# A change to a kernel

A Trainium2 kernel in raw Bass for eight cores. Each change is traced through the code before it is run; then its result is given, and at the end why.

## The inputs

From the reference program:

~~~python
D_MODEL = 1024
BATCH = 4
SEQ = 4096
DEPTH = 2
DEC_BATCH = 128
DEC_SEQ = 8
PAST_LEN = 8192
PAGE_SIZE = 128
N_HEADS = 16
N_KV_HEADS = 2
HEAD_DIM = 64
GROUP = N_HEADS // N_KV_HEADS
ATTN_WIDTH = N_HEADS * HEAD_DIM
KV_WIDTH = N_KV_HEADS * HEAD_DIM
CONV_DIM = D_MODEL
CONV_GROUPS = 16
CONV_WIDTH = 3
WINDOW = 128
BLOCK = 128
N_BUCKETS = 32
MAX_DISTANCE = 128
D_FF = 4 * D_MODEL
N_BRANCH = 2
N_MOD = 6
RMS_EPS = 1e-6
NEG_INF = -1e30
PROJ_COLS = 3 * CONV_DIM + ATTN_WIDTH + 2 * KV_WIDTH + N_BRANCH * D_MODEL
SPLITS = (CONV_DIM, 2 * CONV_DIM, 3 * CONV_DIM, 3 * CONV_DIM + ATTN_WIDTH,
          3 * CONV_DIM + ATTN_WIDTH + KV_WIDTH, 3 * CONV_DIM + ATTN_WIDTH + 2 * KV_WIDTH)
kernel_name = "hybrid_conv_swa_sink_decoder_step"
def setup_inputs(seed: int = 0) -> dict:
    key = jax.random.key(seed)
    ks = jax.random.split(key, 26)
    def nrm(k, shape, scale):
        return jax.random.normal(k, shape, jnp.float32) * scale
    buf = min(WINDOW, PAST_LEN)
    return {
        "x_prompt": nrm(ks[0], (BATCH, SEQ, D_MODEL), 1.0),
        "x_sample": nrm(ks[1], (DEC_BATCH, DEC_SEQ, D_MODEL), 1.0),
        "c_prompt": nrm(ks[2], (BATCH, D_MODEL), 1.0),
        "c_sample": nrm(ks[3], (DEC_BATCH, D_MODEL), 1.0),
        "state_conv": nrm(ks[4], (DEPTH, DEC_BATCH, CONV_WIDTH - 1, CONV_DIM), 1.0),
        "cache_k": nrm(ks[5], (DEPTH, DEC_BATCH, buf, N_KV_HEADS, HEAD_DIM), 1.0),
        "cache_v": nrm(ks[6], (DEPTH, DEC_BATCH, buf, N_KV_HEADS, HEAD_DIM), 1.0),
        "w_ada": nrm(ks[7], (DEPTH, D_MODEL, N_MOD * D_MODEL), 0.3 * D_MODEL ** -0.5),
        "b_ada": nrm(ks[8], (DEPTH, N_MOD * D_MODEL), 0.02),
        "g_pre1": 1.0 + nrm(ks[9], (DEPTH, D_MODEL), 0.05),
        "w_in": nrm(ks[10], (DEPTH, D_MODEL, PROJ_COLS), D_MODEL ** -0.5),
        "conv_w": nrm(ks[11], (DEPTH, CONV_WIDTH, CONV_DIM), CONV_WIDTH ** -0.5),
        "w_br_conv": nrm(ks[12], (DEPTH, CONV_DIM, D_MODEL), CONV_DIM ** -0.5),
        "w_br_attn": nrm(ks[13], (DEPTH, ATTN_WIDTH, D_MODEL), ATTN_WIDTH ** -0.5),
        "w_o": nrm(ks[14], (DEPTH, D_MODEL, D_MODEL), D_MODEL ** -0.5),
        "sinks": nrm(ks[15], (DEPTH, N_HEADS), 0.5),
        "g_post1": 1.0 + nrm(ks[16], (DEPTH, D_MODEL), 0.05),
        "g_pre2": 1.0 + nrm(ks[17], (DEPTH, D_MODEL), 0.05),
        "w_ff1": nrm(ks[18], (DEPTH, D_MODEL, D_FF), D_MODEL ** -0.5),
        "w_ff2": nrm(ks[19], (DEPTH, D_FF, D_MODEL), D_FF ** -0.5),
        "g_post2": 1.0 + nrm(ks[20], (DEPTH, D_MODEL), 0.05),
        "rel_table": nrm(ks[21], (N_BUCKETS, N_HEADS), 0.5),
    }
~~~

## The kernel

This version passes the check below. Parts that the changes do not touch are left out, as marked.

~~~python
import math
from contextlib import ExitStack
import numpy as np
import concourse.bass as bass
import concourse.mybir as mybir
from concourse.bass_utils import run_bass_kernel_spmd
F32 = mybir.dt.float32
BF16 = mybir.dt.bfloat16
AF = mybir.ActivationFunctionType
ALU = mybir.AluOpType
NCORES = 8
D = 1024
NCH = 8
DEPTH = 2
NPB = 18
NSEQ = 16
PROJ = 6400
DFF = 4096
EPS = 1e-6
WCOLS = 256
def _rel_bucket_np(dist):
    n = np.maximum(dist, 0)
    max_exact = 16
    nf = np.maximum(n, 1).astype(np.float32)
    large = max_exact + (np.log(nf / np.float32(max_exact)) / np.float32(math.log(128 / max_exact))
                         * np.float32(32 - max_exact)).astype(np.int32)
    large = np.minimum(large, 31)
    return np.where(n < max_exact, n, large)
def _frev():
    f = np.zeros((33, 383), np.float32)
    for y in range(383):
        dist = 255 - y
        if 0 <= dist < 128:
            f[int(_rel_bucket_np(np.array(dist))), y] = 1.0
        else:
            f[32, y] = 1.0
    return f
# ... lines 38 to 52 left out
def _attn_row_perm():
    rows = []
    for c in range(8):
        rows += list(range(c * 64, (c + 1) * 64))
        rows += list(range((8 + c) * 64, (9 + c) * 64))
    return np.array(rows)
class Signal:
    def __init__(self, sem, name, step, counted):
        self.sem, self.name, self.step = sem, name, step
        self.counted = counted
        self.n = 0
        self.at = {}
    def done(self, ins, *keys):
        ins.then_inc(self.sem, self.step)
        self.n += self.step
        for key in keys:
            assert key not in self.at, (self.name, key)
            self.at[key] = self.n
class Engine:
    def __init__(self, e):
        self.e = e
        self.passed = {}
    def wait_ge(self, sig, *key):
        if sig.counted is None:
            return
        v = sig.counted[key]
        if v > self.passed.get(sig.name, 0):
            self.passed[sig.name] = v
            self.e.wait_ge(sig.sem, v)
T = 384
NTILE = 6
NWSLOT = 11
PER_PASS = 69
W_CG, W_KV, W_Q, W_GATE, W_BG, W_BRC, W_BRA, W_WO, W_FF1, W_FF2 = 0, 8, 9, 13, 21, 25, 29, 33, 37, 53
PARTS = {"sc1": (0, 8, 0, "a"), "sh1": (1, 0, None, "b"), "ga1": (2, 16, 8, "g"),
         "sc2": (3, 32, 16, "a"), "sh2": (4, 24, None, "b"), "ga2": (5, 40, 24, "g")}
MODS = {(0, 1): (0, "ga1"), (0, 2): (0, "sc2"), (0, 3): (0, "sh2"), (0, 4): (0, "ga2"),
        (0, 5): (1, "sh1"), (0, 6): (1, "sc1"), (0, 7): (1, "ga1"), (0, 8): (1, "sc2"),
        (1, 1): (1, "sh2"), (1, 2): (1, "ga2")}
class Tile:
    def __init__(self, t):
        self.t, self.group, self.side = t, t // 2, t % 2
        self.has_s = t == NTILE - 1
        self.Tp = 256 if self.has_s else 384
        self.slot = 1 + 3 * self.side
    def lo(self, l):
        return 128 if self.t == 0 and l == 1 else 0
    def is_s(self, j):
        return self.has_s and j == 2
    def units(self, l):
        return [(j, quad) for j in range(self.lo(l) // 128, 3) for quad in range(2)]
TL = [Tile(t) for t in range(NTILE)]
def slice_of(kind, m):
    if kind in ("cg", "xc"):
        return W_CG + m, 0 if kind == "cg" else 1
    if kind in ("k", "v"):
        return W_KV, 0 if kind == "k" else 1
    first = {"q": W_Q, "gate": W_GATE, "bg": W_BG, "brc": W_BRC, "bra": W_BRA, "wo": W_WO, "ff1": W_FF1}[kind]
    return first + m // 2, m % 2
def following(t, l):
    if l + 1 < DEPTH:
        return t, l + 1
    return (t + 2, 0) if t + 2 < NTILE else None
def norm_chain(t, l, which, at):
    out = [(at["rms"], ("stat", which, t, l, 7)), (at["rms"], ("rms", which, t, l))]
    nxt = (t, l) if which == "post1" else following(t, l)
    pre = "pre2" if which == "post1" else "pre1"
    for c in range(NCH):
        out.append((at["res"][c], ("res", which, t, l, c)))
        if nxt and c > 1:
            out.append((at["res"][c], ("sq", pre) + nxt + (c - 2,)))
    if nxt:
        out += [(at["res"][7], ("sq", pre) + nxt + (6,)), (at["res"][7], ("sq", pre) + nxt + (7,))]
        out.append((at["pre"], ("rms", pre) + nxt))
        for c in range(NCH):
            out.append((at["nrm"][c], ("nrm", pre) + nxt + (c,)))
    return out
AT_WO = {"rms": 0, "res": (1, 2, 3, 4, 6, 8, 10, 12), "pre": 14, "nrm": (14, 14, 15, 15, 16, 16, 17, 17)}
AT_FF1 = {"rms": 1, "res": (3, 3, 4, 5, 6, 7, 8, 9), "pre": 12, "nrm": (12, 12, 12, 13, 14, 15, 16, 17)}
AT_FF2 = {"rms": 1, "res": (1, 1, 3, 3, 5, 5, 7, 7), "pre": 11, "nrm": (11, 11, 11, 13, 13, 13, 13, 13)}
AT_GATE = {"rms": 1, "res": (3, 3, 4, 5, 6, 7, 7, 8), "pre": 11, "nrm": (11, 11, 11, 12, 13, 14, 15, 16)}
def woven(units, extras):
    out, extras = [], list(extras)
    for end, steps in units:
        out += steps
        while extras and extras[0][0] <= end:
            out.append(extras.pop(0)[1])
    return out + [s for _, s in extras]
def dense_block(t, l, kinds, first=0):
    return [(first + i, [("dense", t, l, kind, m)]) for i, (kind, m) in enumerate(kinds)]
def head_block(t, l, kinds, first=0):
    four = tuple(kinds[:4])
    return [(first + 1, [("four", t, l, four, 0)]), (first + 3, [("four", t, l, four, 1)])] + dense_block(t, l, kinds[4:], first + 4)
def ff2_block(t, l, ms, first=0):
    out = []
    for i, m in enumerate(ms):
        out.append((first + 4 * i + 1, [("ff2", t, l, m, 0)] + ([("stat", "post2", t, l, m - 1)] if m else [])))
        out.append((first + 4 * i + 3, [("ff2", t, l, m, 1)]))
    return out
def conv_block(t, l):
    out = [("dense", t, l, "bg", 0)]
    for m in range(1, NCH):
        out += [("dense", t, l, "bg", m), ("conv", t, l, m - 1)]
    return out + [("conv", t, l, 7)] + [("dense", t, l, "brc", m) for m in range(NCH)]
def attention_events(a, b, l):
    units = [(t, l, n) for t in (a, b) for n in range(len(TL[t].units(l)))]
    def score(u, kb):
        return [("sc",) + u + (kb,), ("ex",) + u + (kb,), ("pr",) + u + (kb,)]
    events = [score(units[0], 0), score(units[0], 1)]
    for i, u in enumerate(units):
        if i + 1 < len(units):
            events.append(score(units[i + 1], 0))
        else:
            events.append([])
        events.append([("wd",) + u, ("fd",) + u, ("fo",) + u])
        if i + 1 < len(units):
            events.append(score(units[i + 1], 1))
    return events
def with_attention(work, events):
    cost = [{"conv": 3, "mod": 10, "carry": 0}.get(s[0], 8) for s in work]
    out, done, total, late = [], 0, sum(cost), []
    i = 0
    for s, w in zip(work, cost):
        out.append(s)
        out += late
        late = []
        done += w
        while i < len(events) and done * len(events) >= (i + 0.5) * total:
            out += events[i][:2]
            late += events[i][2:]
            i += 1
    return out + late + [x for e in events[i:] for x in e]
def make_plan():
    plan = [("sq", "pre1", 0, 0, c) for c in range(NCH)] + [("rms", "pre1", 0, 0)]
    plan += [("mod", 0, "sc1"), ("mod", 0, "sh1")]
    plan += [("nrm", "pre1", 0, 0, c) for c in range(NCH)]
    first_b = [(3, ("h_norm",))] + [(6 + c // 2, ("sq", "pre1", 1, 0, c)) for c in range(NCH)] + [(11, ("rms", "pre1", 1, 0))]
    first_b += [(11 + c // 2, ("nrm", "pre1", 1, 0, c)) for c in range(NCH)]
    cgxc = [(kind, m) for m in range(NCH) for kind in ("cg", "xc")]
    ff1 = [("ff1", m) for m in range(32)]
    for group in range(NTILE // 2):
        for l in range(DEPTH):
            a, b = 2 * group, 2 * group + 1
            def mods(n):
                return [("mod",) + MODS[l, n]] if group == 0 and (l, n) in MODS else []
            last = (group - 1, 1) if l == 0 else (group, 0)
            for t in (a, b):
                p = head_block(t, l, [("q", m) for m in range(6)])
                kv = [("dense", t, l, "k", 0), ("v", t, l)]
                if TL[t].has_s:
                    kv += [("kvout", l, 1), ("kvout", l, 2)]
                p += [(7, kv + ([("diag", group, l)] if t == b else []))] + dense_block(t, l, [("gate", m) for m in range(12)], 8)
                if t == 0 and l == 0:
                    p.append((19, [("h_kv",)]))
                extras = []
                if t == a:
                    extras = first_b if last[0] < 0 else norm_chain(2 * last[0] + 1, last[1], "post2", AT_GATE)
                plan += woven(p, extras)
            plan += mods(1)
            plan += [("dense", a, l, "q", m) for m in (6, 7)]
            work = [("dense", a, l) + s for s in cgxc] + ([("h_u",)] if a == 0 and l == 0 else []) + [("carry", a, l)]
            work += [("dense", b, l, "q", m) for m in (6, 7)] + [("dense", b, l) + s for s in cgxc] + [("carry", b, l)]
            work += mods(2) + conv_block(a, l) + conv_block(b, l) + mods(3)
            plan += with_attention(work, attention_events(a, b, l)) + [("kvcopy", group, l)]
            for t in (a, b):
                p = dense_block(t, l, [("gate", m) for m in range(12, 16)])
                p += dense_block(t, l, [("bra", m) for m in range(NCH)], 4)
                wo = head_block(t, l, [("wo", m) for m in range(NCH)], 12)
                wo[2][1].extend([("stat", "post1", t, l, m) for m in range(4)])
                for m in range(5, NCH):
                    wo[m - 2][1].append(("stat", "post1", t, l, m - 1))
                plan += woven(p + wo, norm_chain(a, l, "post1", AT_WO) if t == b else [])
            plan += mods(4)
            for t in (a, b):
                plan += woven(head_block(t, l, ff1[:20]), norm_chain(b, l, "post1", AT_FF1) if t == a else [])
            plan += mods(5)
            for t in (a, b):
                plan += woven(dense_block(t, l, ff1[20:]) + ff2_block(t, l, range(2), 12), [])
            plan += mods(6)
            for t in (a, b):
                plan += woven(ff2_block(t, l, range(2, 4)), [])
            plan += mods(7)
            for t in (a, b):
                plan += woven(ff2_block(t, l, range(4, 8)), norm_chain(a, l, "post2", AT_FF2) if t == b else [])
            plan += mods(8)
    b = NTILE - 1
    end = {"rms": 0, "res": (0,) * 8}
    return plan + [s for _, s in norm_chain(b, DEPTH - 1, "post2", end)]
PLAN = make_plan()
def weight_order():
    out, seen = [], set()
    def use(key):
        if key not in seen:
            seen.add(key)
            out.append(key)
    for s in PLAN:
        if s[0] == "mod":
# ... lines 250 to 259 left out
WORDER = weight_order()
WINDEX = {key: k for k, key in enumerate(WORDER)}
def emit(nc, counts):
    def din(name, shape):
        return nc.dram_tensor(name, list(shape), F32, kind="ExternalInput").ap()
    def dout(name, shape):
        return nc.dram_tensor(name, list(shape), F32, kind="ExternalOutput").ap()
# ... lines 267 to 285 left out
    kvp = dout("kvp", [DEPTH, 128, 256])
    kvsn = dout("kvsn", [DEPTH, 128, 256])
# ... lines 288 to 290 left out
    def sb(name, shape, dt):
        return es.enter_context(nc.sbuf_tensor(name, list(shape), dt))
    signals = {}
    def signal(name, step=1):
        s = Signal(es.enter_context(nc.semaphore(name)), name, step, None if counts is None else counts[name])
        signals[name] = s
        return s
    xT = [sb("xT%d" % s, [128, NCH, T], F32) for s in range(2)]
    hu = [sb("hu%d" % s, [128, NCH * T + NCH * (T + 2)], BF16) for s in range(2)]
    big = [sb("big%d" % s, [128, 32, T], BF16) for s in range(2)]
    sqr2 = sb("sqr2", [128, 4, T], BF16)
    sqr = [sqr2[:, 2 * s:2 * s + 2, :] for s in range(2)]
    tmpc = sqr2[:].rearrange("p a t -> p (a t)").bitcast(F32).rearrange("p (u t) -> p u t", u=2)
    rstd = [sb("rstd%d" % s, [128, T], F32) for s in range(2)]
    hb = [h[:, 0:NCH * T].rearrange("p (c t) -> p c t", c=NCH) for h in hu]
    u_p = [h[:, NCH * T:NCH * T + NCH * (T + 2)].rearrange("p (c t) -> p c t", c=NCH) for h in hu]
    mixed = [h[:, 0:2 * NCH * T].bitcast(F32).rearrange("p (c t) -> p c t", c=NCH) for h in hu]
    att = sb("att", [128, 5120], F32)
    expS = att[:, 0:2048].rearrange("p (k n) -> p k n", k=2)
    PT = att[:, 2048:4096].bitcast(BF16).rearrange("p (u k g c q) -> p u k g c q", u=2, k=2, g=2, c=4)
    rD = att[:, 4096:5120].rearrange("p (u c q) -> p u c q", u=2, c=4)
    xpre = att[:, 0:NCH * T].rearrange("p (c t) -> p c t", c=NCH)
    tmpn = att[:, 3072:4608].rearrange("p (u t) -> p u t", u=4)
    kvout = att[:, 4864:5120]
    bdmf = att[:, 0:128]
    identf = att[:, 128:256]
    frev = att[0:33, 256:639]
    relx = att[0:33, 639:655]
    frevb0 = att[0:33, 768:960].bitcast(BF16)[:, 0:382]
    frevb1 = att[0:33, 960:1152].bitcast(BF16)[:, 0:382]
    relh = att[0:33, 1152:1160].bitcast(BF16)
    rell = att[0:33, 1160:1168].bitcast(BF16)
    bflat = big[1].rearrange("p c t -> p (c t)")
    xh = bflat[:, 3072:5120].bitcast(F32).rearrange("p (c t) -> p c t", c=NCH)
    hh = bflat[:, 5120:6144].rearrange("p (c t) -> p c t", c=NCH)
    sqh = bflat[:, 6144:7168].rearrange("p (c t) -> p c t", c=NCH)
    rstdh = bflat[:, 7168:7424].bitcast(F32)
    cgh = bflat[:, 7424:7456].bitcast(F32).rearrange("p (c t) -> p c t", c=NCH)
    tmph = bflat[:, 7680:9728].bitcast(F32).rearrange("p (c t) -> p c t", c=NCH)
# ... lines 330 to 344 left out
    ones64 = sb("ones64", [128, 64], BF16)
    identb = sb("identb", [128, 128], BF16)
    bdm = sb("bdm", [128, 128], BF16)
    epsc = sb("epsc", [128, 1], F32)
    wslot = sb("wslot", [128, NWSLOT, 8 * WCOLS], BF16)
    pall = es.enter_context(nc.psum_tensor("pall", [128, 4096], F32))
    BANK_D, BANK_O = 6, 7
    def bank(i):
        return pall[:, i * 512:(i + 1) * 512]
    ps_full = signal("ps_full")
    a_evac, a_sq, a_norm, a_att, a_set = signal("a_evac"), signal("a_sq"), signal("a_norm"), signal("a_att"), signal("a_set")
    v_evac, v_norm, v_u = signal("v_evac"), signal("v_norm"), signal("v_u")
    v_att, v_mlp, v_set = signal("v_att"), signal("v_mlp"), signal("v_set")
    w_here = [signal("w_here%d" % i, 16) for i in range(NWSLOT)]
    x_here = [[signal("x_here%d%d" % (s, h), 16) for h in range(2)] for s in range(2)]
    xpre_here = [signal("xpre_here%d" % h, 16) for h in range(2)]
    xh_here, pack_here, setup_here = signal("xh_here", 16), signal("pack_here", 16), signal("setup_here", 16)
    ck_here, cv_here, sc_here = signal("ck_here", 16), signal("cv_here", 16), signal("sc_here", 16)
    y_out = [[signal("y_out%d%d" % (s, h), 16) for h in range(4)] for s in range(2)]
    kv_out, cache_out, convp_out, convs_out = signal("kv_out", 16), signal("cache_out", 16), signal("convp_out", 16), signal("convs_out", 16)
    def wsource(key):
        if key[0] == "mod":
            return w_ada[key[1], PARTS[key[2]][1] // 2 + key[3]]
        _, _, l, i = key
        if i < W_BRC:
            return w_in[l, i]
        if i < W_BRA:
            return w_brc[l, i - W_BRC]
        if i < W_WO:
            return w_bra[l, i - W_BRA]
        if i < W_FF1:
            return w_o[l, i - W_WO]
        if i < W_FF2:
            return w_ff1[l, i - W_FF1]
        return w_ff2[l, i - W_FF2]
    def wview(k, kch):
        return wslot[:, k % NWSLOT, :].rearrange("p (c e) -> p c e", c=kch)
    def row(gofs, l):
        return l * 104 + gofs
    def lo_of(which, t, l):
        return 0 if which == "pre1" else TL[t].lo(l)
    def x_of(which, t, l):
        return xpre if which == "pre1" and l == 0 and t >= 2 else xT[TL[t].side]
    def wait_x(eng, which, t, l, c):
        if which == "pre1" and l == 0:
            if t >= 2:
                eng.wait_ge(xpre_here[c // 4], t)
            else:
                eng.wait_ge(x_here[TL[t].side][c // 4], t)
        elif which == "pre1":
            eng.wait_ge(v_norm, "x", "post2", t, l - 1, c)
        else:
            eng.wait_ge(v_norm, "x", "post1", t, l, c)
    def square_of(which, t, m):
        s = TL[t].side
        if which == "post1":
            return big[s][:, 16 + m, :]
        if which == "pre2":
            return big[s][:, 24 + m, :]
        if which == "pre1":
            return big[s][:, m, :]
        return sqr[s][:, m % 2, :]
    AFFINE = {"pre1": (0, 1), "pre2": (3, 4)}
    GAIN = {"wo": (2, "ga1", "post1"), "ff2": (5, "ga2", "post2")}
    PART_OF = {0: "sc1", 1: "sh1", 3: "sc2", 4: "sh2"}
    bank_of = {}
    att_units = [s[1:] for s in PLAN if s[0] == "wd"]
    unit_index = {u: i for i, u in enumerate(att_units)}
    first_unit = {(t // 2, l): n for t, l, n in reversed(att_units)}
    first_unit = {key: [u for u in att_units if (u[0] // 2, u[1]) == key][0] for key in first_unit}
    last_unit = {key: [u for u in att_units if (u[0] // 2, u[1]) == key][-1] for key in first_unit}
    def tensor_program(pe):
# ... lines 417 to 419 left out
        def next_bank():
            ring["dense"] += 1
            return 2 + ring["dense"] % 4 if held["attention"] else ring["dense"] % 6
        def claim(b):
            if b in emptied:
                pe.wait_ge(emptied[b][0], *emptied[b][1])
        def mm(out, lhsT, rhs, start, stop, **kw):
            return pe.e.matmul(out, lhsT=lhsT, rhs=rhs, start=start, stop=stop, **kw)
        def slice_here(k):
            pe.wait_ge(w_here[k % NWSLOT], k)
        def h_ready(which, t, l, c):
            pe.wait_ge(v_norm, "hb", which, t, l, c)
        def operand(kind, t, l, c, lo):
            s = TL[t].side
            if kind == "brc":
                pe.wait_ge(v_evac, "conv", t, l, c)
                return big[s][:, 16 + c, lo:T]
            if kind == "bra":
                pe.wait_ge(v_att, "fo", t, l, len(TL[t].units(l)) - 1)
                return big[s][:, 24 + c, lo:T]
            if kind == "wo":
# ... lines 441 to 444 left out
        def freed(kind, t, l, m):
            if kind == "xc":
                return (v_u, ("u", t, l, m))
            if kind in ("brc", "bra"):
                return (v_evac, (kind, t, l, m))
            if kind in ("wo", "ff2") and TL[t].has_s:
                return (v_evac, (kind, t, l, m))
            return (a_evac, (kind, t, l, m))
        def first_column(kind, t, l):
            return 0 if kind in ("cg", "xc", "k") else TL[t].lo(l)
        def dense(t, l, kind, m):
            g = TL[t]
            i, half = slice_of(kind, m)
# ... lines 458 to 467 left out
            emptied[b] = freed(kind, t, l, m)
        def four(t, l, tiles, part):
            g = TL[t]
            if part == 0:
                held["four"] = [next_bank() for _ in tiles]
                for b in held["four"]:
                    claim(b)
            for c in range(4 * part, 4 * part + 4):
                for (kind, m), b in zip(tiles, held["four"]):
# ... lines 477 to 481 left out
                    if c == NCH - 1:
                        ps_full.done(ins, (kind, t, l, m), *([("w", k)] if g.side == 1 and half == 1 else []))
                        bank_of[kind, t, l, m] = b
                        emptied[b] = freed(kind, t, l, m)
        def ff2(t, l, m, half):
            g = TL[t]
            k = WINDEX["pass", g.group, l, W_FF2 + 2 * m + half]
# ... lines 489 to 518 left out
        def kv_tokens(l, j):
            t = NTILE - 1
            k = WINDEX["pass", TL[t].group, l, W_KV]
            wv = wview(k, 8)
            b = next_bank()
            claim(b)
            for c in range(NCH):
                h_ready("pre1", t, l, c)
                ins = mm(bank(b)[:, 0:256], hb[1][:, c, j * 128:(j + 1) * 128], wv[:, c, :], c == 0, c == NCH - 1)
            ps_full.done(ins, ("kvout", l, j), *([("w", k)] if j == 2 else []))
            bank_of["kvout", l, j] = b
            emptied[b] = (a_evac, ("kvout", l, j))
        def halo_norm():
            claim(BANK_O)
            for c in range(NCH):
                pe.wait_ge(a_sq, "h")
                ins = mm(bank(BANK_O)[:, 0:128], ones_m[:], sqh[:, c, :], c == 0, c == NCH - 1)
            ps_full.done(ins, ("h_stats",))
            emptied[BANK_O] = (a_norm, ("h_ln",))
# ... lines 538 to 551 left out
        def halo_kv():
            b = next_bank()
            claim(b)
            k = WINDEX["pass", 0, 0, W_KV]
            wv = wview(k, 8)
            for c in range(NCH):
                mm(bank(b)[:, 0:128], wv[:, c, 0:128], hh[:, c, :], c == 0, c == NCH - 1)
            for c in range(NCH):
                ins = mm(bank(b)[:, 128:256], hh[:, c, :], wv[:, c, 128:256], c == 0, c == NCH - 1)
            ps_full.done(ins, ("h_kv",))
            bank_of["h_kv"] = b
            emptied[b] = (v_evac, ("h_v",))
        def stat(which, t, l, m):
            b = BANK_D + TL[t].side
            lo = lo_of(which, t, l)
            if m == 0:
                claim(b)
            pe.wait_ge(a_sq, which, t, l, m)
            ins = mm(bank(b)[:, lo:T], ones_m[:], square_of(which, t, m)[:, lo:T], m == 0, m == NCH - 1)
            if m == NCH - 1:
                ps_full.done(ins, ("stats", which, t, l))
                emptied[b] = (a_norm, ("ln", which, t, l))
        def conv(t, l, m):
            g = TL[t]
            lo, Tp = g.lo(l), g.Tp
# ... lines 577 to 589 left out
        def scores(t, l, n, kb):
# ... lines 591 to 596 left out
            claim(1)
            pe.wait_ge(a_evac, "q", t, l, 4 * quad + 3)
            pe.wait_ge(a_evac, "k", t, l, 0)
            if g.side == 0 and j == 0 and g.group > 0:
                pe.wait_ge(v_u, "kvcopy", g.group - 1, l)
# ... lines 602 to 613 left out
        def weigh(t, l, n):
# ... lines 615 to 640 left out
            if last_unit[g.group, l] == (t, l, n):
                held["attention"] = False
        def mod(l, part):
            b = next_bank()
            claim(b)
# ... lines 646 to 699 left out
    def scalar_program(act):
        e = act.e
        rstd_user, tmpc_user, exp_user = {}, {}, {}
        def copy(out, in_, **kw):
            return e.activation(out=out, in_=in_, func=AF.Copy, **kw)
        def square(which, t, l, c):
            lo = lo_of(which, t, l)
            wait_x(act, which, t, l, c)
            a_sq.done(e.activation(out=square_of(which, t, c)[:, lo:T], in_=x_of(which, t, l)[:, c, lo:T], func=AF.Square), (which, t, l, c))
        def rms(which, t, l):
            s, lo = TL[t].side, lo_of(which, t, l)
            act.wait_ge(ps_full, "stats", which, t, l)
            if s in rstd_user:
                act.wait_ge(v_norm, "r", *rstd_user[s])
            rstd_user[s] = (which, t, l)
            a_norm.done(e.activation(out=rstd[s][:, lo:T], in_=bank(BANK_D + s)[:, lo:T], func=AF.Ln, bias=epsc[:, 0:1]), ("ln", which, t, l))
            act.wait_ge(a_norm, "ln", which, t, l)
            a_norm.done(e.activation(out=rstd[s][:, lo:T], in_=rstd[s][:, lo:T], func=AF.Exp, scale=-0.5), ("rstd", which, t, l))
        def scaled(t, l, kind, m):
            g, lo = TL[t], TL[t].lo(l)
            kg, part, which = GAIN[kind]
            pv = bank(bank_of[kind, t, l, m])
            act.wait_ge(ps_full, kind, t, l, m)
            act.wait_ge(v_set, "der", l, part)
            a_sq.done(e.activation(out=square_of(which, t, m)[:, lo:T], in_=pv[:, lo:T], func=AF.Square), (which, t, l, m))
            a_evac.done(e.activation(out=mixed[g.side][:, m, lo:g.Tp], in_=pv[:, lo:g.Tp], func=AF.Identity, scale=der[:, l, kg, m, 0:1]), (kind, t, l, m))
        def evac(t, l, kind, m):
            g, lo, s = TL[t], TL[t].lo(l), TL[t].side
            if kind in ("xc", "brc", "bra"):
                return
            if kind == "wo":
                return scaled(t, l, kind, m)
            act.wait_ge(ps_full, kind, t, l, m)
            pv = bank(bank_of[kind, t, l, m])
            if kind == "cg":
                if m % 2 in tmpc_user:
                    act.wait_ge(v_u, "u", *tmpc_user[m % 2])
                tmpc_user[m % 2] = (t, l, m)
                ins = copy(tmpc[:, m % 2, :], pv[:, 0:T])
            elif kind == "k":
                if g.side == 1 and g.group > 0:
                    act.wait_ge(v_u, "kvcopy", g.group - 1, l)
                ins = copy(kT[:, l, g.slot:g.slot + 3, :].rearrange("p a b -> p (a b)"), pv[:, 0:T])
            elif kind == "q":
                ins = copy(big[s][:, 24 + m, lo:T], pv[:, lo:T], scale=0.125)
            elif kind == "bg":
                ins = copy(big[s][:, 16 + m, lo:T], pv[:, lo:T])
            elif kind == "gate":
                ins = e.activation(out=big[s][:, m, lo:T], in_=pv[:, lo:T], func=AF.Sigmoid)
            else:
                ins = e.activation(out=big[s][:, m, lo:T], in_=pv[:, lo:T], func=AF.Relu)
            a_evac.done(ins, (kind, t, l, m))
        def kv_block(l, j):
            act.wait_ge(ps_full, "kvout", l, j)
            if (l, j) != (0, 1):
                act.wait_ge(kv_out, *((l, 1) if j == 2 else (l - 1, 2)))
            a_evac.done(copy(kvout, bank(bank_of["kvout", l, j])[:, 0:256]), ("kvout", l, j))
        def exps(t, l, n, kb):
            if kb in exp_user:
                act.wait_ge(v_att, "pr", *exp_user[kb])
            exp_user[kb] = (t, l, n, kb)
            act.wait_ge(ps_full, "sc", t, l, n, kb)
            a_att.done(e.activation(out=expS[:, kb, :], in_=pall[:, 0:1024], func=AF.Exp), ("ex", t, l, n, kb))
        def inverse(t, l, n):
            rv = rD[:, unit_index[t, l, n] % 2]
            act.wait_ge(v_att, "fd", t, l, n)
            a_att.done(e.activation(out=rv, in_=rv, func=AF.Ln), ("lnD", t, l, n))
            act.wait_ge(a_att, "lnD", t, l, n)
            a_att.done(e.activation(out=rv, in_=rv, func=AF.Exp, scale=-1.0), ("rD", t, l, n))
        def halo_norm():
            act.wait_ge(xh_here, "xh")
            a_sq.done(e.activation(out=sqh, in_=xh, func=AF.Square), ("h",))
            act.wait_ge(ps_full, "h_stats")
            a_norm.done(e.activation(out=rstdh, in_=bank(BANK_O)[:, 0:128], func=AF.Ln, bias=epsc[:, 0:1]), ("h_ln",))
            act.wait_ge(a_norm, "h_ln")
            a_norm.done(e.activation(out=rstdh, in_=rstdh, func=AF.Exp, scale=-0.5), ("h_rstd",))
            act.wait_ge(v_norm, "h_t")
            act.wait_ge(v_set, "der", 0, "sh1")
            for c in range(NCH):
                ins = e.activation(out=hh[:, c, :], in_=tmph[:, c, :], func=AF.Identity, scale=der[:, 0, 0, c, 0:1], bias=der[:, 0, 1, c, 0:1])
            a_norm.done(ins, ("hh",))
        act.wait_ge(pack_here, "pack")
        a_set.done(e.activation(out=scT[:].rearrange("p c n -> p (c n)"), in_=cinT, func=AF.Silu), ("scT",))
        a_set.done(e.activation(out=es_t, in_=es_t, func=AF.Exp), ("es",))
        for kb in range(2):
            for b in range(4):
                act.wait_ge(ps_full, "E", kb, b)
                a_set.done(e.activation(out=Etab[:, kb, :, 32 * b:32 * b + 32], in_=bank(4 * kb + b).rearrange("p (h i) -> p h i", i=32), func=AF.Exp), ("Etab", kb, b))
        act.wait_ge(v_set, "eps")
        for s in PLAN:
            if s[0] == "dense":
# ... lines 791 to 808 left out
            elif s[0] == "h_u":
                act.wait_ge(ps_full, "h_u")
                a_evac.done(copy(cgh, bank(bank_of["h_u"])[:, 0:16].rearrange("p (c t) -> p c t", t=2)), ("h_cg",))
            elif s[0] == "h_kv":
                act.wait_ge(ps_full, "h_kv")
                a_evac.done(copy(kT[:, 0, 0, :], bank(bank_of["h_kv"])[:, 0:128]), ("h_k",))
    def vector_program(dve):
        e = dve.e
        tmpn_user, pt_user, held = {}, {}, {"ff1": None}
        def tt(out, a, b, op):
            return e.tensor_tensor(out=out, in0=a, in1=b, op=op)
        def cp(out, in_):
            return e.tensor_copy(out=out, in_=in_)
        def ts(out, in0, s, op):
            return e.tensor_scalar(out=out, in0=in0, scalar1=s, scalar2=None, op0=op)
        def by_seq(l, k, c):
            return der[:, l, k, c, 1:17].unsqueeze(2).to_broadcast([128, 16, 8])
        def seqs(v):
            return v.rearrange("p (s i) -> p s i", i=8)
        def normed(which, t, l, c, i):
# ... lines 829 to 832 left out
            if i % 4 in tmpn_user:
                dve.wait_ge(v_norm, "hb", *tmpn_user[i % 4])
            tmpn_user[i % 4] = (which, t, l, c)
            v_norm.done(tt(tv[:, lo:T], x_of(which, t, l)[:, c, lo:T], rstd[g.side][:, lo:T], ALU.mult), ("t", which, t, l, c),
# ... lines 837 to 839 left out
            dve.wait_ge(v_set, "der", l, PART_OF[kb])
            dve.wait_ge(v_norm, "t", which, t, l, c)
            v_norm.done(e.tensor_scalar(out=hb[g.side][:, c, lo:g.Tp], in0=tv[:, lo:g.Tp], scalar1=der[:, l, ka, c, 0:1], scalar2=der[:, l, kb, c, 0:1],
                                        op0=ALU.mult, op1=ALU.add), ("hp" if g.has_s else "hb", which, t, l, c))
            if g.has_s:
                sv = seqs(tv[:, g.Tp:T])
                dve.wait_ge(v_norm, "t", which, t, l, c)
                dve.wait_ge(v_set, "der", l, PART_OF[ka])
                v_norm.done(tt(sv, sv, by_seq(l, ka, c), ALU.mult), ("ts", which, t, l, c))
                dve.wait_ge(v_norm, "ts", which, t, l, c)
                dve.wait_ge(v_set, "der", l, PART_OF[kb])
                v_norm.done(tt(seqs(hb[1][:, c, g.Tp:T]), sv, by_seq(l, kb, c), ALU.add), ("hb", which, t, l, c))
        def residual(which, t, l, c):
# ... lines 853 to 855 left out
            dve.wait_ge(a_norm, "rstd", which, t, l)
            dve.wait_ge(a_evac, kind, t, l, c)
            if g.has_s:
                dve.wait_ge(v_evac, kind, t, l, c)
            if which == "post1" and l == 0:
                dve.wait_ge(x_here[g.side][c // 4], t)
            v_norm.done(tt(mv, mv, rstd[g.side][:, lo:T], ALU.mult), ("m", which, t, l, c), *([("r", which, t, l)] if c == 7 else []))
            dve.wait_ge(v_norm, "m", which, t, l, c)
            v_norm.done(tt(xv, mv, xv, ALU.add), ("x", which, t, l, c))
        def scaled_sample(l, kind, m):
            t = NTILE - 1
            kg, part, _ = GAIN[kind]
            dve.wait_ge(a_evac, kind, t, l, m)
            v_evac.done(tt(seqs(mixed[1][:, m, 256:T]), seqs(bank(bank_of[kind, t, l, m])[:, 256:T]), by_seq(l, kg, m), ALU.mult), (kind, t, l, m))
        def gated(t, l, m):
            g = TL[t]
            dve.wait_ge(ps_full, "xc", t, l, m)
            dve.wait_ge(a_evac, "cg", t, l, m)
            pv, cg = bank(bank_of["xc", t, l, m]), tmpc[:, m % 2, :]
            if not g.has_s:
# ... lines 876 to 888 left out
        def evac(t, l, kind, m):
# ... lines 890 to 892 left out
            elif kind == "brc":
                dve.wait_ge(ps_full, "brc", t, l, m)
                dve.wait_ge(a_evac, "gate", t, l, m)
                v_evac.done(tt(big[s][:, m, lo:T], bank(bank_of["brc", t, l, m])[:, lo:T], big[s][:, m, lo:T], ALU.mult), ("brc", t, l, m))
            elif kind == "bra":
                dve.wait_ge(ps_full, "bra", t, l, m)
                dve.wait_ge(a_evac, "gate", t, l, 8 + m)
                v_evac.done(tt(big[s][:, 8 + m, lo:T], bank(bank_of["bra", t, l, m])[:, lo:T], big[s][:, 8 + m, lo:T], ALU.mult), ("bra", t, l, m))
                dve.wait_ge(v_evac, "bra", t, l, m)
# ... lines 902 to 908 left out
        def squared(t, l, m):
            s, lo = TL[t].side, TL[t].lo(l)
            dve.wait_ge(a_evac, "ff1", t, l, m)
            v_mlp.done(tt(big[s][:, m, lo:T], big[s][:, m, lo:T], big[s][:, m, lo:T], ALU.mult), (t, l, m))
        def convolved(t, l, m):
            s, lo = TL[t].side, TL[t].lo(l)
            dve.wait_ge(ps_full, "conv", t, l, m)
            dve.wait_ge(a_evac, "bg", t, l, m)
            v_evac.done(tt(big[s][:, 16 + m, lo:T], bank(bank_of["conv", t, l, m])[:, lo:T], big[s][:, 16 + m, lo:T], ALU.mult), ("conv", t, l, m))
        def carry(t, l):
            g = TL[t]
            dve.wait_ge(v_u, "u", t, l, 7)
            ins = cp(u_p[g.side][:, :, 0:2], ucarry[:, l])
            if g.has_s:
                v_u.done(ins, ("carry", t, l))
                return
            v_u.done(ins, ("head", t, l))
            if t == 0:
                v_u.done(ts(u_p[0][:, :, 128:130], u_p[0][:, :, 128:130], hmask, ALU.mult))
            dve.wait_ge(v_u, "head", t, l)
            v_u.done(cp(ucarry[:, l], u_p[g.side][:, :, T:T + 2]), ("carry", t, l))
        def values(t, l):
            g = TL[t]
            dve.wait_ge(ps_full, "v", t, l)
            v_evac.done(cp(vtm[:, l, g.slot:g.slot + 3, :].rearrange("p a b -> p (a b)"), bank(bank_of["v", t, l])[:, 0:T]), ("v", t, l))
# ... lines 934 to 961 left out
        def denominator(t, l, n):
            j, quad = TL[t].units(l)[n]
            dve.wait_ge(ps_full, "D", t, l, n)
            dve.wait_ge(a_set, "es")
            if TL[t].group == 2:
                dve.wait_ge(kv_out, l, 2)
            v_att.done(tt(rD[:, unit_index[t, l, n] % 2], bank(BANK_D).rearrange("p (c q) -> p c q", c=4),
                          es_t[:, l * 8 + 4 * quad:l * 8 + 4 * quad + 4].unsqueeze(2).to_broadcast([128, 4, 128]), ALU.add), ("fd", t, l, n))
        def attended(t, l, n):
            j, quad = TL[t].units(l)[n]
            dve.wait_ge(ps_full, "O", t, l, n)
            dve.wait_ge(a_att, "rD", t, l, n)
            v_att.done(tt(big[TL[t].side][:, 24 + 4 * quad:28 + 4 * quad, j * 128:(j + 1) * 128], bank(BANK_O).rearrange("p (c q) -> p c q", c=4),
                          rD[:, unit_index[t, l, n] % 2], ALU.mult), ("fo", t, l, n))
        def diagonals(group, l):
            if (group, l) != (0, 0):
                last = (2 * group + 1, 0) if l else (2 * group - 1, 1)
                dve.wait_ge(ps_full, "conv", *last, 7)
            dve.wait_ge(v_set, "identb")
            dve.wait_ge(pack_here, "pack")
            for j in range(3):
                for c in range(NCH):
                    col = row(32, l) + j * 8 + c
                    ins = ts(diag[:, j * 8 + c, :], identb[:], vecsT[:, col:col + 1], ALU.mult)
            v_set.done(ins, ("diag", group, l))
        def kv_copy(group, l):
            if group == 2:
                return
            dve.wait_ge(v_evac, "v", 2 * group + 1, l)
            dve.wait_ge(a_evac, "k", 2 * group + 1, l, 0)
            v_u.done(cp(vtm[:, l, 0, :], vtm[:, l, 6, :]))
            v_u.done(cp(kT[:, l, 0, :], kT[:, l, 6, :]), ("kvcopy", group, l))
        def mod(l, part):
            k, r, gofs, form = PARTS[part]
            dst = der[:, l, k]
            dve.wait_ge(ps_full, "mod", l, part)
            dve.wait_ge(pack_here, "pack")
            name = ("der", l, part)
# ... lines 1000 to 1004 left out
            gvec = vecsT[:, row(gofs, l):row(gofs, l) + 8].unsqueeze(2).to_broadcast([128, NCH, 17])
            dve.wait_ge(v_set, "mod", l, part)
            if form == "a":
                v_set.done(ts(dst, dst, 1.0, ALU.add), ("one", l, part))
                dve.wait_ge(v_set, "one", l, part)
            v_set.done(tt(dst, dst, gvec, ALU.mult), name)
        v_set.done(e.memset(epsc[:], EPS), ("eps",))
# ... lines 1012 to 1023 left out
        for s in PLAN:
# ... lines 1025 to 1062 left out
            elif s[0] == "h_u":
                dve.wait_ge(a_evac, "h_cg")
                v_u.done(tt(ucarry[:, 0], bank(bank_of["h_u"])[:, 16:32].rearrange("p (c t) -> p c t", t=2), cgh, ALU.mult), ("h_u",))
                dve.wait_ge(v_u, "h_u")
            elif s[0] == "h_kv":
                dve.wait_ge(a_evac, "h_k")
                v_evac.done(cp(vtm[:, 0, 0, :], bank(bank_of["h_kv"])[:, 128:256]), ("h_v",))
    def gpsimd_program(pool):
        e = pool.e
        for k, key in enumerate(WORDER):
            if k >= NWSLOT:
                pool.wait_ge(ps_full, "w", k - NWSLOT)
            w_here[k % NWSLOT].done(e.dma_start(out=wslot[:, k % NWSLOT, :], in_=wsource(key)), (k,))
            for l in range(DEPTH):
                if key == (("pass", 0, 0, W_FF1), ("pass", 2, 0, W_FF1 - 1))[l]:
                    if l > 0:
                        pool.wait_ge(ps_full, "O", NTILE - 1, l - 1, 5)
                    ck_here.done(e.dma_start(out=kcT[:].rearrange("p s t -> p (s t)"), in_=ckT[l]), (l,))
                    cv_here.done(e.dma_start(out=vc[:].rearrange("p s t -> p (s t)"), in_=cvk[l]), (l,))
    def sync_program(sp):
        e = sp.e
        def load(sig, buf, t, half):
            cs = slice(4 * half, 4 * half + 4)
            sig.done(e.dma_start(out=buf[:, cs, :], in_=xin[t, :, cs, :]), (t,))
        setup_here.done(e.dma_start(out=att[:, 0:655], in_=setup), ("setup",))
        pack_here.done(e.dma_start(out=pack[:], in_=lasting), ("pack",))
        for half in range(2):
            load(x_here[0][half], xT[0], 0, half)
        sp.wait_ge(w_here[7], 7)
        xh_here.done(e.dma_start(out=xh, in_=xh_d), ("xh",))
        for half in range(2):
            load(x_here[1][half], xT[1], 1, half)
        sc_here.done(e.dma_start(out=ustl[:].rearrange("p c t -> p (c t)"), in_=sconv[0]), (0,))
        for s in PLAN:
            if s[0] == "kvcopy" and s[2] == 1 and s[1] < 2:
                b = 2 * s[1] + 1
                sp.wait_ge(v_att, "fo", b, 1, len(TL[b].units(1)) - 1)
                for half in range(2):
                    load(xpre_here[half], xpre, b + 1, half)
            elif s[0] == "nrm" and s[1] == "pre1" and s[3] == 0 and s[2] >= 2 and s[4] == 7:
                t = s[2]
                if TL[t].side == 0:
                    for half in range(2):
                        sp.wait_ge(v_norm, "t", "pre1", t, 0, 4 * half + 3)
                        load(xpre_here[half], xpre, t + 1, half)
                for half in range(2):
                    for q in (2 * half, 2 * half + 1):
                        sp.wait_ge(y_out[TL[t].side][q], t - 2)
                    load(x_here[TL[t].side][half], xT[TL[t].side], t, half)
            elif s[0] == "res" and s[1] == "post2" and s[3] == 1 and s[4] % 2 == 1:
                t, c = s[2], s[4]
                sp.wait_ge(v_norm, "x", "post2", t, 1, c)
                y_out[TL[t].side][c // 2].done(e.dma_start(out=yout[t, :, c - 1:c + 1, :], in_=xT[TL[t].side][:, c - 1:c + 1, :]), (t,))
            elif s[0] == "kvout":
                l, j = s[1], s[2]
                sp.wait_ge(a_evac, "kvout", l, j)
                kv_out.done(e.dma_start(out=kvp[l] if j == 1 else kvsn[l], in_=kvout), (l, j))
            elif s[0] == "carry" and s[1] == NTILE - 1:
                l = s[2]
                sp.wait_ge(v_u, "u", NTILE - 1, l, 7)
                convp_out.done(e.dma_start(out=convp[l], in_=utail[:].rearrange("p c t -> p (c t)")), (l,))
                convs_out.done(e.dma_start(out=convs[l], in_=ustl[:].rearrange("p c t -> p (c t)")), (l,))
                if l + 1 < DEPTH:
                    sp.wait_ge(convs_out, l)
                    sc_here.done(e.dma_start(out=ustl[:].rearrange("p c t -> p (c t)"), in_=sconv[l + 1]), (l + 1,))
            elif s[0] == "carry" and s[1] == 3:
                l = s[2]
                cache_out.done(e.dma_start(out=ks[l], in_=ck[l][:, 8:128, :]), ("k", l))
                cache_out.done(e.dma_start(out=vs[l], in_=cv[l][:, 8:128, :]), ("v", l))
        sp.wait_ge(cache_out, "v", DEPTH - 1)
        sp.wait_ge(kv_out, DEPTH - 1, 2)
        sp.wait_ge(convp_out, DEPTH - 1)
        sp.wait_ge(convs_out, DEPTH - 1)
        for s in range(2):
            for q in range(4):
                sp.wait_ge(y_out[s][q], NTILE - 2 + s)
    with es:
        with nc.Block() as block:
            @block.tensor
            def _(e):
                tensor_program(Engine(e))
            @block.scalar
            def _(e):
                scalar_program(Engine(e))
            @block.vector
            def _(e):
                vector_program(Engine(e))
            @block.gpsimd
            def _(e):
                gpsimd_program(Engine(e))
            @block.sync
            def _(e):
                sync_program(Engine(e))
    return {name: s.at for name, s in signals.items()}
def build_program():
    counts = emit(bass.Bass("TRN2", target_bir_lowering=False), None)
    nc = bass.Bass("TRN2", target_bir_lowering=False)
    emit(nc, counts)
    return nc
_CACHE = {}
def _prep(x_prompt, x_sample, c_prompt, c_sample, state_conv, cache_k, cache_v,
# ... lines 1164 to 1171 left out
    def wtile(w):
        L, K, N = w.shape
        return np.ascontiguousarray(w.reshape(L, K // 128, 128, N // WCOLS, WCOLS).transpose(0, 3, 2, 1, 4)).reshape(
            L, N // WCOLS, 128, (K // 128) * WCOLS)
# ... lines 1176 to 1196 left out
    def chunks(rows):
        return np.ascontiguousarray(rows.reshape(-1, NCH, 128).transpose(2, 1, 0))
# ... lines 1199 to 1207 left out
        b, half = core // 2, core % 2
# ... lines 1209 to 1243 left out
    def rows(a, n):
        return a.reshape(128, NCH, n).transpose(2, 1, 0).reshape(n, D)
    for core in range(NCORES):
        b, half = core // 2, core % 2
# ... lines 1248 to 1263 left out
def kernel(**inputs):
    in_maps = _prep(**inputs)
    if "nc" not in _CACHE:
        _CACHE["nc"] = build_program()
    res = run_bass_kernel_spmd(_CACHE["nc"], in_maps, core_ids=list(range(NCORES)))
    return _assemble(res.results)
~~~

## The check

Each version is built for the chip and then run in the instruction-level simulator with its race detector on. The run must end, and the outputs must be finite and agree with the reference within bounds. A version can fail by a data race, a semaphore race, a deadlock, NaN or inf, wrong values, a read of memory that it has not written, or a refusal by the build. The simulator fills memory that was never written with NaN and refuses most reads of bytes that still belong to an earlier tile.

## Change 1, to the kernel above

~~~diff
--- before.py
+++ after.py
@@ -143,6 +143,8 @@
 def head_block(t, l, kinds, first=0):
     four = tuple(kinds[:4])
     return [(first + 1, [("four", t, l, four, 0)]), (first + 3, [("four", t, l, four, 1)])] + dense_block(t, l, kinds[4:], first + 4)
+def pair(t, l, kind, m):
+    return [("four", t, l, ((kind, m), (kind, m + 1)), part) for part in range(2)]
 def ff2_block(t, l, ms, first=0):
     out = []
     for i, m in enumerate(ms):
@@ -153,20 +155,16 @@
     out = [("dense", t, l, "bg", 0)]
     for m in range(1, NCH):
         out += [("dense", t, l, "bg", m), ("conv", t, l, m - 1)]
-    return out + [("conv", t, l, 7)] + [("dense", t, l, "brc", m) for m in range(NCH)]
+    return out + [("conv", t, l, 7)] + pair(t, l, "brc", 0) + [("dense", t, l, "brc", m) for m in range(2, NCH)]
 def attention_events(a, b, l):
     units = [(t, l, n) for t in (a, b) for n in range(len(TL[t].units(l)))]
     def score(u, kb):
         return [("sc",) + u + (kb,), ("ex",) + u + (kb,), ("pr",) + u + (kb,)]
     events = [score(units[0], 0), score(units[0], 1)]
     for i, u in enumerate(units):
-        if i + 1 < len(units):
-            events.append(score(units[i + 1], 0))
-        else:
-            events.append([])
-        events.append([("wd",) + u, ("fd",) + u, ("fo",) + u])
-        if i + 1 < len(units):
-            events.append(score(units[i + 1], 1))
+        more = i + 1 < len(units)
+        events.append(score(units[i + 1], 0) if more else [])
+        events.append([("wd",) + u] + (score(units[i + 1], 1)[:1] if more else []) + [("fd",) + u] + (score(units[i + 1], 1)[1:] if more else []) + [("fo",) + u])
     return events
 def with_attention(work, events):
     cost = [{"conv": 3, "mod": 10, "carry": 0}.get(s[0], 8) for s in work]
@@ -178,8 +176,8 @@
         late = []
         done += w
         while i < len(events) and done * len(events) >= (i + 0.5) * total:
-            out += events[i][:2]
-            late += events[i][2:]
+            out += events[i][:-1]
+            late += events[i][-1:]
             i += 1
     return out + late + [x for e in events[i:] for x in e]
 def make_plan():
@@ -217,10 +215,10 @@
             for t in (a, b):
                 p = dense_block(t, l, [("gate", m) for m in range(12, 16)])
                 p += dense_block(t, l, [("bra", m) for m in range(NCH)], 4)
-                wo = head_block(t, l, [("wo", m) for m in range(NCH)], 12)
-                wo[2][1].extend([("stat", "post1", t, l, m) for m in range(4)])
-                for m in range(5, NCH):
-                    wo[m - 2][1].append(("stat", "post1", t, l, m - 1))
+                wo = [(13, pair(t, l, "wo", 0))]
+                for m in range(2, NCH):
+                    wo.append((12 + m, [("dense", t, l, "wo", m)] + ([("stat", "post1", t, l, m - 2)])))
+                wo[-1][1].append(("stat", "post1", t, l, 6))
                 plan += woven(p + wo, norm_chain(a, l, "post1", AT_WO) if t == b else [])
             plan += mods(4)
             for t in (a, b):
@@ -309,9 +307,10 @@
     expS = att[:, 0:2048].rearrange("p (k n) -> p k n", k=2)
     PT = att[:, 2048:4096].bitcast(BF16).rearrange("p (u k g c q) -> p u k g c q", u=2, k=2, g=2, c=4)
     rD = att[:, 4096:5120].rearrange("p (u c q) -> p u c q", u=2, c=4)
-    xpre = att[:, 0:NCH * T].rearrange("p (c t) -> p c t", c=NCH)
+    xpre = [att[:, 0:NCH * T].rearrange("p (c t) -> p c t", c=NCH),
+            big[0][:, 8:24, :].rearrange("p c t -> p (c t)").bitcast(F32).rearrange("p (c t) -> p c t", c=NCH)]
     tmpn = att[:, 3072:4608].rearrange("p (u t) -> p u t", u=4)
-    kvout = att[:, 4864:5120]
+    kvout = [None, att[:, 4608:4864], att[:, 4864:5120]]
     bdmf = att[:, 0:128]
     identf = att[:, 128:256]
     frev = att[0:33, 256:639]
@@ -357,7 +356,7 @@
     v_att, v_mlp, v_set = signal("v_att"), signal("v_mlp"), signal("v_set")
     w_here = [signal("w_here%d" % i, 16) for i in range(NWSLOT)]
     x_here = [[signal("x_here%d%d" % (s, h), 16) for h in range(2)] for s in range(2)]
-    xpre_here = [signal("xpre_here%d" % h, 16) for h in range(2)]
+    xpre_here = [[signal("xpre_here%d%d" % (s, h), 16) for h in range(2)] for s in range(2)]
     xh_here, pack_here, setup_here = signal("xh_here", 16), signal("pack_here", 16), signal("setup_here", 16)
     ck_here, cv_here, sc_here = signal("ck_here", 16), signal("cv_here", 16), signal("sc_here", 16)
     y_out = [[signal("y_out%d%d" % (s, h), 16) for h in range(4)] for s in range(2)]
@@ -384,11 +383,11 @@
     def lo_of(which, t, l):
         return 0 if which == "pre1" else TL[t].lo(l)
     def x_of(which, t, l):
-        return xpre if which == "pre1" and l == 0 and t >= 2 else xT[TL[t].side]
+        return xpre[TL[t].side] if which == "pre1" and l == 0 and t >= 2 else xT[TL[t].side]
     def wait_x(eng, which, t, l, c):
         if which == "pre1" and l == 0:
             if t >= 2:
-                eng.wait_ge(xpre_here[c // 4], t)
+                eng.wait_ge(xpre_here[TL[t].side][c // 4], t)
             else:
                 eng.wait_ge(x_here[TL[t].side][c // 4], t)
         elif which == "pre1":
@@ -745,15 +744,17 @@
             elif kind == "bg":
                 ins = copy(big[s][:, 16 + m, lo:T], pv[:, lo:T])
             elif kind == "gate":
+                if g.side == 0 and g.group > 0 and l == 0:
+                    act.wait_ge(v_norm, "t", "pre1", t + 1, 0, min(7, max(0, m - 8) // 2))
                 ins = e.activation(out=big[s][:, m, lo:T], in_=pv[:, lo:T], func=AF.Sigmoid)
             else:
                 ins = e.activation(out=big[s][:, m, lo:T], in_=pv[:, lo:T], func=AF.Relu)
             a_evac.done(ins, (kind, t, l, m))
         def kv_block(l, j):
             act.wait_ge(ps_full, "kvout", l, j)
-            if (l, j) != (0, 1):
-                act.wait_ge(kv_out, *((l, 1) if j == 2 else (l - 1, 2)))
-            a_evac.done(copy(kvout, bank(bank_of["kvout", l, j])[:, 0:256]), ("kvout", l, j))
+            if l > 0:
+                act.wait_ge(kv_out, l - 1, 2)
+            a_evac.done(copy(kvout[j], bank(bank_of["kvout", l, j])[:, 0:256]), ("kvout", l, j))
         def exps(t, l, n, kb):
             if kb in exp_user:
                 act.wait_ge(v_att, "pr", *exp_user[kb])
@@ -1098,13 +1099,9 @@
                 b = 2 * s[1] + 1
                 sp.wait_ge(v_att, "fo", b, 1, len(TL[b].units(1)) - 1)
                 for half in range(2):
-                    load(xpre_here[half], xpre, b + 1, half)
+                    load(xpre_here[0][half], xpre[0], b + 1, half)
             elif s[0] == "nrm" and s[1] == "pre1" and s[3] == 0 and s[2] >= 2 and s[4] == 7:
                 t = s[2]
-                if TL[t].side == 0:
-                    for half in range(2):
-                        sp.wait_ge(v_norm, "t", "pre1", t, 0, 4 * half + 3)
-                        load(xpre_here[half], xpre, t + 1, half)
                 for half in range(2):
                     for q in (2 * half, 2 * half + 1):
                         sp.wait_ge(y_out[TL[t].side][q], t - 2)
@@ -1113,10 +1110,14 @@
                 t, c = s[2], s[4]
                 sp.wait_ge(v_norm, "x", "post2", t, 1, c)
                 y_out[TL[t].side][c // 2].done(e.dma_start(out=yout[t, :, c - 1:c + 1, :], in_=xT[TL[t].side][:, c - 1:c + 1, :]), (t,))
+            elif s[0] == "ff2" and s[2] == 1 and s[3:] == (7, 1) and TL[s[1]].side == 0 and s[1] + 3 < NTILE:
+                sp.wait_ge(ps_full, "ff2", s[1], 1, 7)
+                for half in range(2):
+                    load(xpre_here[1][half], xpre[1], s[1] + 3, half)
             elif s[0] == "kvout":
                 l, j = s[1], s[2]
                 sp.wait_ge(a_evac, "kvout", l, j)
-                kv_out.done(e.dma_start(out=kvp[l] if j == 1 else kvsn[l], in_=kvout), (l, j))
+                kv_out.done(e.dma_start(out=kvp[l] if j == 1 else kvsn[l], in_=kvout[j]), (l, j))
             elif s[0] == "carry" and s[1] == NTILE - 1:
                 l = s[2]
                 sp.wait_ge(v_u, "u", NTILE - 1, l, 7)
~~~

### Trace

1. Hunks in order.
 - `pair` is added: two `four` steps over tiles m and m+1 of one kind.
 - `conv_block`: brc 0 and 1 become a pair.
 - `attention_events`: the next unit's kb=1 score steps move into the `wd` event, around `fd`.
 - `with_attention`: all but an event's last step go out at once.
 - `wo`: a pair for m=0,1, then dense m with stat m-2, then stat 6.
 - `xpre` becomes a list: att columns 0..3071, and big[0] chunks 8..23. `kvout` becomes two att ranges.
 - `xpre_here` becomes per side; `x_of` and `wait_x` follow.
 - `evac` on ScalarE: gate tiles of side 0, group > 0, layer 0 gain a wait on `v_norm`.
 - `kv_block`: waits only across layers.
 - `sync_program`: the odd-tile load moves to the `ff2` step (7, 1) of the even tile; the kvout DMA uses `kvout[j]`.

2. The brc pair. Part 0 takes two banks through `next_bank`, part 1 finishes them, and no dense step lies between the two parts. Attention steps may fall between, but scores use columns 0:1024 (banks 0, 1) and `wd` uses banks 6 and 7. The ring uses 2..5 while attention is held, so no bank is shared. The VectorE handler for a `four` step is in left-out lines; `wo` already came through `four`, but whether that handler covers brc is not printed.

3. Attention order. For units u, u+1 the plan now reads: sc(u+1,0), ex, pr; then wd(u), sc(u+1,1), fd(u), ex(u+1,1), pr(u+1,1), with fo(u) late. Can VectorE stall at pr(u+1,1) while ScalarE needs fo(u)? ex(u+1,1) waits for pr(u,1), already earlier on VectorE. `inverse(u)` waits only for fd(u), which is ahead of that pr. PT has two slots by parity, so pr(u+1,1) writes the slot that wd(u-1) read, not wd(u)'s. For the last unit the first event is `[]`, whose slices are empty. No cycle is visible; `probs` and `weigh` are partly left out.

4. The wo stats. For m=2..7 the stats are 0..5 and the final extension adds 6; stat 7 comes from `norm_chain`. The set 0..7 is complete and ordered, with m==0 starting bank 6 or 7 and m==7 stopping it.

5. kvout. j=1 is att 4608:4864 and j=2 is att 4864:5120, both inside rD's u=1 half (4608:5120) and outside tmpn (3072:4608). Two DMAs may now be in flight on `kv_out`, each adding 16. Does any wait accept a mixed count? The value 16 for (0,1) is no longer waited on. The value 32 for (0,2) needs both full counts. Layer 1's increments follow ScalarE's wait for 32, so they cannot fill it in. `denominator` in group 2 still waits for (l, 2). This closes.

6. The size of xpre[1]: 16 chunks x 384 bf16 = 6144 bf16 = 3072 fp32 = 8 x 384. Chunk c occupies big[0] chunks 8+2c and 9+2c. The load for tile 3 is issued after `ps_full "ff2" 0,1,7`, so PE has finished reading tile 0's activations in big[0]. Squares of pre1 for tile 2 use chunks 0..7, disjoint from the load.

7. Who overwrites chunks 8..23 first in group 1? Gate m of tile 2 writes chunk m. Gates 8, 9 need c=0 read; 10, 11 need c=1; 12, 13 need c=2; 14, 15 need c=3. The index `min(7, max(0, m - 8) // 2)` gives just that. bg writes 16..23 later, behind tile 3's dense cg/xc work, which requires every pre1 chunk of tile 3.

8. The guard on gates 0..7. `max(0, m - 8) // 2` is 0 there, so gate 0 of tile 2 also emits `act.wait_ge(v_norm, "t", "pre1", 3, 0, 0)`. Where in the plan is that normalisation? For group 1, l=0, t=a=2, `last` = (0, 1), and extras are `norm_chain(1, 1, "post2", AT_GATE)`. `following(1, 1)` is (3, 0), so the chain carries tile 3's pre1 squares, rms and nrm.

9. Unit ends in that head: four at 1 and 3, q at 4 and 5, kv at 7, gate i at 8+i. `woven` appends an extra after the first unit whose end reaches its number. res 7 has 8, so squares 5, 6 and 7 of tile 3 follow gate 0. `"pre": 11` puts `("rms", "pre1", 3, 0)` after gate 3, and nrm chunks 0..2 follow it. The diff leaves AT_GATE unchanged.

10. Follow ScalarE through it. At gate 0 it waits for VectorE's "t" of tile 3, chunk 0. That product reads `rstd[g.side]`, written by `rms("pre1", 3, 0)`, a ScalarE job four gates later. That rms waits for `"stats"`, whose last matmul waits for `a_sq` of chunk 7, a ScalarE square also after gate 0. ScalarE's queue is strict FIFO, as the Trainium skill's tensor engine page states, so it cannot pass the wait.

11. Could something defuse the wait? `Engine.wait_ge` skips a value only if ScalarE already waited for an equal or higher `v_norm` count. Counts follow VectorE's issue order, and this "t" lies after everything ScalarE awaited before, such as tile 1's post2 residual outputs. Could VectorE run nrm early? It walks the same PLAN; its rstd wait in `normed` is left out, but without it the result would be a race, and the passing code shows none. The ScalarE handling of a dense step is left out at lines 791 to 808; only an evacuation delayed past rms would escape, and no printed line delays it.

12. Gates 8..11 at units 16..19 follow nrm 0 and 1 and would pass; the fault is in gates 0..3. The same pattern recurs for tile 4.

13. Weighing. Attention order, kvout and the load into big[0] close on printed lines. The certain fault is the self-dependence of ScalarE at gate 0 of tile 2: it waits on a VectorE product that needs ScalarE's later squares and rms. Group 0 does not meet the condition (`g.group > 0`), so the run is expected to get as far as group 1 and then stop. The forecast is a deadlock.

Verdict before the run: it deadlocks (chance of passing: 7 in 100).

### Result

The version deadlocked.

~~~text
DeadlockException: Deadlock detected!
simulate(): machine quiescent with 5 timeline(s) still parked — deadlock:
  Core 0: ACT waits for DVE, DVE waits for ACT.
  Core 0: ACT is stuck at I-21100 (EventSemaphore, just before kernel.py:749): v_norm (Sem107) is 273 and must be >= 274. DVE I-24891 (TensorTensor, kernel.py:820) would add 1, but comes 1 instruction after I-24890, where DVE is stuck; 559 more instructions would add to it.
  Core 0: DVE is stuck at I-24890 (EventSemaphore, just before kernel.py:820): a_norm (Sem103) is 37 and must be >= 39. ACT I-21112 (Activation, kernel.py:714) would add 1, but comes 12 instructions after I-21100, where ACT is stuck; 61 more instructions would add to it.
  Core 0: PL is stuck at I-28186 (EventSemaphore, just before kernel.py:1076): ps_full (Sem100) is 680 and must be >= 691. PE I-7681 (Matmult, kernel.py:426) would add 1, but comes 5 instructions after I-7676, where PE is stuck; 1222 more instructions would add to it.
  Core 0: SP is stuck at I-28768 (EventSemaphore, just before kernel.py:1087): v_att (Sem109) is 92 and must be >= 188. DVE I-24946 (TensorTensor, kernel.py:820) would add 1, but comes 56 instructions after I-24890, where DVE is stuck; 199 more instructions would add to it.
  Core 0: PE is stuck at I-7676 (EventSemaphore, just before kernel.py:426): a_sq (Sem102) is 142 and must be >= 143. ACT I-21102 (Activation, kernel.py:707) would add 1, but comes 2 instructions after I-21100, where ACT is stuck; 242 more instructions would add to it.
~~~

## Trying a fix

Steps 8 to 10 found it: ACT waits for v_norm 274 at gate 0, DVE for a_norm 39, PE for a_sq 143, both due from later ACT instructions. Gates 0 to 7 never touch xpre[1], so only gates from 8 need the wait.

~~~diff
--- before.py
+++ after.py
@@ -745,5 +745,5 @@
                 ins = copy(big[s][:, 16 + m, lo:T], pv[:, lo:T])
             elif kind == "gate":
-                if g.side == 0 and g.group > 0 and l == 0:
+                if g.side == 0 and g.group > 0 and l == 0 and m >= 8:
                     act.wait_ge(v_norm, "t", "pre1", t + 1, 0, min(7, max(0, m - 8) // 2))
                 ins = e.activation(out=big[s][:, m, lo:T], in_=pv[:, lo:T], func=AF.Sigmoid)
~~~

Gate 8 sits at unit 16. Tile 3's squares and rms are queued before it, and its product for chunk 0 stands after gate 3 in VectorE's order, so the cycle is gone. Gates 8 to 15 still protect chunks 8 to 15, and bg follows every tile 3 product through PE. The group 1 and 2 code has not run yet, so the new load and the split kvout could still show a race; on the printed lines both are ordered. Chance of passing: 88 in 100.

The patched version passed the check.

The pass confirms that ScalarE's cycle is gone at tiles 2 and 4; the patched version was not run on a chip. The patch cures the fault and gives up no part of the change. The forecast's "The group 1 and 2 code has not run yet" is too wide: PE was stuck on tile 3's square 5, so squares 0 to 4 had already read the new load. Its "on the printed lines both are ordered" goes too far for the load: the `ps_full` step of `ff2` and the first waits of `normed` are left out. The pass settles that order for the simulator only. No hunk is proven alone.

## Why change 1 failed

An in-order engine must not wait for a product that needs work it issues later itself. The rule comes from the code and the message. Before the change the odd tile was loaded into `att`, which no gate writes, so gates needed no such wait. The Trainium skill ("TensorE: Matmul & The Clock Gate") states that ScalarE's queue is strict FIFO, so a chip would be expected to hang too (not run).

The trace in hindsight. The forecast of a deadlock was right, for the right cause. Steps 8 to 10 decided it. Step 13 overstates in saying that the attention order closes on printed lines, since step 3 notes that `probs` and `weigh` are partly left out. It overstates for the load into `big[0]` as well, since the `ps_full` step of `ff2` and the waits of `normed` are not printed. Step 11 leaned on the unprinted ScalarE dispatch and `normed`; the message settles both, with ACT stopped at the gate and DVE waiting on `a_norm`. The pass of the patched version settles steps 2 and 3 for the simulator: the unprinted `four` handling of brc and the attention order. The failing run stopped before step 12's repeat at tile 4.

To carry over. When a wait is added on an in-order engine, trace the awaited product back through the plan and see whether it needs work that the same engine issues later. If the index of the wait is clamped, do this for the clamped cases too.
